# A change to a kernel

A Trainium2 kernel in Tile. Each change is traced through the code before it is run; then its result is given, and at the end why.

## The inputs

From the reference program:

~~~python
D_MODEL = 2048
BATCH = 1
SEQ = 256
DEPTH = 1
CHUNK = 64
EPS = 1e-6
PLE_DIM = 256
POOL_WINDOWS = (2, 4, 8, 16)
POOL_WIDTH = D_MODEL // 2
POOL_GROUP_DIM = POOL_WIDTH // len(POOL_WINDOWS)
SGU_BLOCK = 128
SGU_GROUPS = 8
SGU_WIDTH = D_MODEL // 2
SGU_GROUP_DIM = SGU_WIDTH // SGU_GROUPS
N_IN = POOL_WIDTH + 2 * SGU_WIDTH
N_EXPERT_GROUPS = 4
EXPERTS_PER_GROUP = 8
N_EXPERTS = N_EXPERT_GROUPS * EXPERTS_PER_GROUP
TOP_K_EXPERT = 2
D_EXPERT = D_MODEL // 4
MOE_BLOCK_ROWS = 256
kernel_name = "hybrid_pool_sgu_hmoe_block"
_drawn_inputs = setup_inputs
def setup_inputs(seed: int = 0) -> dict:
    key = jax.random.key(seed)
    ks = jax.random.split(key, 32)
    L, D = DEPTH, D_MODEL
    def nrm(k, shape, fan_in):
        return jax.random.normal(k, shape, jnp.float32) * (fan_in ** -0.5)
    def gain(k, shape):
        return 1.0 + 0.02 * jax.random.normal(k, shape, jnp.float32)
    def bias(k, shape, scale=0.02):
        return scale * jax.random.normal(k, shape, jnp.float32)
    return {
        "x": jax.random.normal(ks[0], (BATCH, SEQ, D), jnp.float32),
        "p": jax.random.normal(ks[1], (DEPTH, BATCH, SEQ, PLE_DIM), jnp.float32),
        "g_mix": gain(ks[2], (L, D)),
        "w_in": nrm(ks[3], (L, D, N_IN), D),
        "w_pool": nrm(ks[4], (L, len(POOL_WINDOWS), POOL_GROUP_DIM, POOL_GROUP_DIM), POOL_GROUP_DIM),
        "pool_scale": gain(ks[5], (L, POOL_WIDTH)),
        "w_branch_a": nrm(ks[6], (L, POOL_WIDTH, D), POOL_WIDTH),
        "sgu_ln_g": gain(ks[7], (L, SGU_WIDTH)),
        "sgu_ln_b": bias(ks[8], (L, SGU_WIDTH)),
        "w_spatial": nrm(ks[9], (L, SGU_GROUPS, SGU_BLOCK, SGU_BLOCK), SGU_BLOCK),
        "b_spatial": gain(ks[10], (L, SGU_GROUPS, SGU_BLOCK)),
        "w_branch_b": nrm(ks[11], (L, SGU_WIDTH, D), SGU_WIDTH),
        "w_merge_gate": nrm(ks[12], (L, D, 2 * D), D),
        "b_merge_gate": bias(ks[13], (L, 2 * D)),
        "w_out": nrm(ks[14], (L, D, D), D),
        "g_ffn": gain(ks[15], (L, D)),
        "w_router_group": nrm(ks[16], (L, D, N_EXPERT_GROUPS), D),
        "b_router_group": bias(ks[17], (L, N_EXPERT_GROUPS), 0.01),
        "w_router_expert": nrm(ks[18], (L, N_EXPERT_GROUPS, D, EXPERTS_PER_GROUP), D),
        "b_router_expert": bias(ks[19], (L, N_EXPERT_GROUPS, EXPERTS_PER_GROUP), 0.01),
        "w_exp_gate": nrm(ks[20], (L, N_EXPERTS, D, D_EXPERT), D),
        "w_exp_up": nrm(ks[21], (L, N_EXPERTS, D, D_EXPERT), D),
        "w_exp_down": nrm(ks[22], (L, N_EXPERTS, D_EXPERT, D), D_EXPERT),
        "g_ple": gain(ks[23], (L, D)),
        "w_ple_gate": nrm(ks[24], (L, D, D), D),
        "b_ple_gate": bias(ks[25], (L, D)),
        "w_ple_up": nrm(ks[26], (L, PLE_DIM, D), PLE_DIM),
        "g_final": gain(ks[27], (D,)),
    }
def setup_inputs(seed=0):
    import zlib
    import numpy as np
    out = dict(_drawn_inputs(seed))
    spreads = {}
    factors = {'pool_scale': 3.132,
     'sgu_ln_g': 7.834,
     'sgu_ln_b': 4.728,
     'b_spatial': 4.494,
     'b_merge_gate': 3.975,
     'g_ffn': 3.009,
     'b_router_group': 6.767,
     'b_router_expert': 4.432,
     'g_ple': 8.0,
     'b_ple_gate': 8.0,
     'g_final': 2.822}
    for name, (base, spread) in spreads.items():
        noise = np.random.default_rng([zlib.crc32(name.encode()), seed]).standard_normal(out[name].shape)
        drawn = base * np.exp(spread * noise) if base else spread * noise
        out[name] = __import__('jax').numpy.asarray(drawn.astype(out[name].dtype))
    for name, factor in factors.items():
        out[name] = (out[name] * factor).astype(out[name].dtype)
    return out
~~~

## The kernel

This version passes the check below. Parts that the changes do not touch are left out, as marked.

~~~python
from collections import deque
import concourse.bass as bass
import concourse.tile as tile
from concourse import mybir
from concourse.bass import ds
F32 = mybir.dt.float32
F32R = mybir.dt.float32r
I32 = mybir.dt.int32
BF16 = mybir.dt.bfloat16
AF = mybir.ActivationFunctionType
OP = mybir.AluOpType
AX = mybir.AxisListType.X
D = 2048
T = 256
EPS = 1e-6
# ... lines 16 to 31 stand in the diff
        self.free = deque()
        self.todo = deque()
        self.ready = deque()
        self.wanted = 0
        self.kept = deque()
        self.passing = []
        self.retiring = False
    def want(self, src, shape):
        self.todo.append((src, shape))
    def pump(self, parts=1):
        while self.free and self.todo:
# ... lines 43 to 53 left out
            self.ready.append((page, view))
    def add(self, *pages, parts=1):
        for page in pages:
            passing = any(page is q for q in self.passing)
            if passing and self.retiring:
                continue
            if self.wanted and not passing:
                self.wanted -= 1
                self.kept.append(page)
            else:
                self.free.append(page)
        self.pump(parts)
    def keep(self, n):
        self.wanted += n
    def claim(self):
        return self.kept.popleft()
    def take(self):
        return self.ready.popleft()
class Flow:
    def __init__(self, nc, pool, bg, bufs=4, look=3):
        self.nc, self.bg = nc, bg
        self.bufs, self.look = bufs, look
        self.hi = [pool.tile([128, 512], F32R, name=f"whi{i}") for i in range(bufs)]
        self.lo = [pool.tile([128, 512], F32R, name=f"wlo{i}") for i in range(bufs)]
        self.n = 0
        self.fifo = deque()
    def push(self, src, mm, after=None):
# ... lines 81 to 83 left out
        hi, lo = self.hi[i], self.lo[i]
        nc.scalar.activation(hi, src, AF.Copy)
        nc.vector.tensor_tensor(lo, src, hi.bitcast(F32), op=OP.subtract)
        self.fifo.append((hi, lo, mm, after))
        if self.bg:
            self.bg.popleft()()
        while len(self.fifo) > self.look:
            self.pop()
    def pop(self):
        hi, lo, mm, after = self.fifo.popleft()
        mm(hi, lo)
        if after:
            after()
    def flush(self):
        while self.fifo:
            self.pop()
def body(tc, x, p, g_mix, w_in, w_pool, pool_scale, w_branch_a, sgu_ln_g, sgu_ln_b, w_spatial,
         b_spatial, w_branch_b, w_merge_gate, b_merge_gate, w_out, g_ffn, w_router_group,
         b_router_group, w_router_expert, b_router_expert, w_exp_gate, w_exp_up, w_exp_down,
# ... lines 103 to 105 left out
    mm = nc.tensor.matmul
    V_, S_, P_ = nc.vector, nc.scalar, nc.gpsimd
# ... lines 108 to 111 left out
    psum = tc.alloc_tile_pool(name="psum", bufs=1, space=bass.MemoryType.PSUM)
    PS = [psum.tile([128, 512], F32, name=f"ps{i}") for i in range(8)]
    cst = tc.alloc_tile_pool(name="cst", bufs=1, side="left")
    base = tc.alloc_tile_pool(name="base", bufs=1, side="left")
    pages = [base.tile([128, 2048], F32, name=f"page{i}") for i in range(N_BASE)]
    X = pages[:2]
    pg_ws, pg_wp, pg_pm, pg_t = pages[2:6]
    st = Stream(nc)
    bg = deque()
    def ple_pages(q):
        c0, w = CHUNKS[q]
        wg = w_ple_gate[0, c0:c0 + w].rearrange("(k p) c -> p k c", p=128)
        cols = 1024 if w == 256 else 512
# ... lines 125 to 131 stand in the diff
            st.want(kp(wi, j, c0, 512), (4, 512))
    for c in range(4):
        for c0 in (0, 2048):
            for j in range(4):
                st.want(kp(wm, j, c0 + 512 * c, 512), (4, 512))
            if c == 0:
                st.want(bcast(b_merge_gate, D, c0).rearrange("p (a b) -> p a b", a=1), (1, D))
        for w in (w_branch_a, w_branch_b):
            for j in range(2):
                st.want(kp(w[0], j, 512 * c, 512), (4, 512))
    for c in range(4):
        for j in range(4):
            st.want(kp(w_out[0], j, 512 * c, 512), (4, 512))
    for P in range(NP):
        if P == PPLE:
            for c in range(2):
                st.want(kp(w_ple_up[0], 0, 1024 * c, 1024, 2), (2, 1024))
        for w in (w_exp_gate, w_exp_up):
# ... lines 150 to 169 stand in the diff
    flow = Flow(nc, spl, bg)
    wk = tc.alloc_tile_pool(name="wk", bufs=1, side="left", reuse_waits="tile")
    V = [wk.tile([128, 1024], F32, name=f"v{b}") for b in range(2)]
    A = [wk.tile([128, 1024], F32, name=f"a{b}") for b in range(2)]
    U = [wk.tile([128, 1024], F32, name=f"u{b}") for b in range(2)]
    lnb = wk.tile([128, 2, 1024], F32, name="lnb")
    rt = tc.alloc_tile_pool(name="rt", bufs=1, side="right", reuse_waits="tile")
    hT = [rt.tile([128, 512], F32R, name=f"hT{k}") for k in range(16)]
    zT = [rt.tile([128, 512], F32R, name=f"zT{k}") for k in range(8)]
    gT = [rt.tile([128, 512], F32R, name=f"gT{k}") for k in range(8)]
# ... lines 180 to 186 left out
    at = 0
    for name, v, n in (("gmix", g_mix[0], 16), ("pscale", pool_scale[0], 8), ("gffn", g_ffn[0], 16),
                       ("gple", g_ple[0], 16), ("bs", b_spatial[0], 8)):
        S_.dma_start(VR[at:at + n, :], v if name == "bs" else v.rearrange("(r c) -> r c", c=128))
        rows[name] = at
        at += n
    VT = cst.tile([128, at], F32, name="VT")
# ... lines 194 to 203 left out
    ident = cst.tile([128, 128], F32, name="ident")
    V_.tensor_scalar(ident, jp, 0.0, None, op0=OP.is_equal)
    tri = cst.tile([128, 128], BF16, name="tri")
    V_.tensor_scalar(tri, jp, 0.0, None, op0=OP.is_gt)
# ... lines 208 to 212 left out
    def keep_warm(n):
        for i in range(n):
            nc.tensor.transpose(PS[4][:, 0:128], ident, ident)
    keep_warm(WARM[0])
    nc.tensor.transpose(PS[7][:, 0:16], VR[0:16, :], ident[0:16, 0:16])
    V_.tensor_copy(VT[:, 0:16], PS[7][:, 0:16])
    keep_warm(WARM[1])
    def vectors():
        nc.tensor.transpose(PS[7][:, 0:at], VR[0:at, :], ident[0:at, 0:at])
        V_.tensor_copy(VT[:, 16:at], PS[7][:, 16:at])
    iot = cst.tile([128, 2, CAP], F32, name="iot")
    P_.iota(iot, pattern=[[WIN, 2], [1, CAP]], base=0, channel_multiplier=0, allow_small_or_imprecise_dtypes=True)
    pid = cst.tile([128, NP], F32, name="pid")
    for h in range(2):
        P_.iota(pid[h * 64:(h + 1) * 64, :], pattern=[[2 * WIN, NP]], base=h * WIN,
# ... lines 228 to 232 left out
    qoff = cst.tile([128, NP], F32, name="qoff")
    P_.iota(qoff, pattern=[[2 * WIN, NP]], base=0, channel_multiplier=0, allow_small_or_imprecise_dtypes=True)
    def inv_rms(ss, name, scale=1.0 / D, n=2):
        y = sm(name, [128, n])
        P_.tensor_scalar(y, ss, scale, EPS, op0=OP.mult, op1=OP.add)
        P_.tensor_tensor(y, y, mhalf[:, 0:n], op=OP.pow)
        return y
    def vmax(dst, src):
        V_.tensor_reduce(dst, src, axis=AX, op=OP.max)
    def vsum(dst, src):
        V_.tensor_reduce(dst, src, axis=AX, op=OP.add)
    def split_to(dst, src, scale=None):
        if scale is None:
            S_.activation(dst[:, 0:T], src, AF.Copy)
            V_.tensor_tensor(dst[:, T:], src, dst[:, 0:T].bitcast(F32), op=OP.subtract)
        else:
            S_.activation(dst[:, 0:T], src, AF.Copy, scale=scale)
            V_.scalar_tensor_tensor(dst[:, T:], src, scale, dst[:, 0:T].bitcast(F32),
                                    op0=OP.mult, op1=OP.subtract)
    def transposes(ps, src, c):
        for b in range(2):
            nc.tensor.transpose(ps[:, b * 128:b * 128 + 128], src[b][:, c * 128:c * 128 + 128], ident)
    misc_n = [0]
    def misc():
        misc_n[0] += 1
        return PS[6 + misc_n[0] % 2]
# ... lines 259 to 263 left out
    def unit(act, evac):
# ... lines 265 to 268 left out
        banks = PS[2 * i], PS[2 * i + 1]
# ... lines 270 to 315 left out
    def sumsq(b, c):
        cs = slice(c * 512, c * 512 + 512)
# ... lines 318 to 342 left out
    def evac_gelu(dst, c):
        def f(b, banks):
            S_.activation(dst[b][:, c * 512:(c + 1) * 512], banks[b], AF.Gelu_apprx_tanh, scale=r0[:, b:b + 1])
        return f
    def ln(b):
# ... lines 348 to 354 left out
        def norm():
            V_.tensor_scalar(V[b], V[b], mv[:, 0:1], small[f"rl{b}"][:, 0:1], op0=OP.subtract, op1=OP.mult)
        def aff(i, h):
            hs = slice(h * 512, h * 512 + 512)
            return lambda: V_.tensor_tensor(V[b][:, hs], V[b][:, hs], lnb[:, i, hs], op=(OP.mult, OP.add)[i])
        return [stats, norm] + [aff(i, h) for i in range(2) for h in range(2)]
    def ws_prep(q):
        def f():
            ps = misc()
            for g in range(4):
                nc.tensor.transpose(ps[:, g * 128:(g + 1) * 128], ws_raw[:, 4 * q + g, :], ident)
            S_.activation(wsT[:, 4 * q:4 * q + 4, :], ps.rearrange("p (g t) -> p g t", g=4), AF.Copy)
            V_.memset(wsT[64:128, 4 * q:4 * q + 4, 0:64], 0.0)
        return f
    two = lambda f, banks: [lambda b=b: f(b, banks) for b in range(2)]
    def skew(*chains, step=1):
        def at(t):
            return lambda: [c[t - i * step]() for i, c in enumerate(chains) if 0 <= t - i * step < len(c)]
        return [at(t) for t in range(max(i * step + len(c) for i, c in enumerate(chains)))]
    rest = lambda: None
    bg.extend([rest] * 8 + [vectors] + [rest] * 7)
    bg.append(lambda: V_.tensor_copy(pt[3], jp))
    bg.append(small_inputs)
    for c in range(4):
        for b in range(2):
            bg.append(lambda b=b, c=c: sumsq(b, c))
    bg.append(r0_done)
    for g in range(4):
        bg.extend(pool_matrix(g))
    unit(hT, lambda banks: two(evac_gelu(V, 0), banks))
    bg.extend([ws_prep(0), ws_prep(1)])
    unit(hT, lambda banks: two(evac_gelu(V, 1), banks) + ln(0) + ln(1))
    zr = [[pg_t[:, (2 * i + k) * T:(2 * i + k + 1) * T] for k in range(2)] for i in range(2)]
    def pool_group(g):
        z = zr[g % 2]
        def win(k):
            ps = []
            def f0():
                ps.append(misc()[:, 0:T])
                cs = slice(g * 256 + k * 128, g * 256 + k * 128 + 128)
                mm(ps[0], A[0][:, cs], pm[:, g, 0:2, :], start=True, stop=False, skip_group_check=True)
                mm(ps[0][:, 128:T], A[1][:, cs], pm[:, g, 2, :], start=False, stop=True, skip_group_check=True)
            return [f0, lambda: S_.activation(z[k], ps[0], AF.Copy)]
        def prod(m):
            ps = []
            def f0():
                ps.append(misc()[:, 0:T])
                for k in range(2):
                    mm(ps[0], wp[:, g, k, m * 128:m * 128 + 128], z[k], start=(k == 0), stop=(k == 1))
            return [f0, lambda: split_to(zT[2 * g + m], ps[0], vec("pscale", 2 * g + m))]
        return skew(win(0), win(1)) + skew(prod(0), prod(1))
    def evac_a(c):
        def f(b, banks):
            S_.activation(A[b][:, c * 512:(c + 1) * 512], banks[b], AF.Copy, scale=r0[:, b:b + 1])
        return lambda banks: two(f, banks) + pool_group(2 * c) + pool_group(2 * c + 1)
    for c in range(2):
        unit(hT, evac_a(c))
    def evac_u(c):
        bank = {}
        def prod(b):
            def f():
                ps = bank[b] = misc()
                for i in range(4):
                    g = 4 * c + i
                    mm(ps[:, i * 128:i * 128 + 128], wsT[:, g, :], V[b][:, g * 128:g * 128 + 128], start=True, stop=True)
            return f
        def gate(b, h):
            def f():
                for i in (2 * h, 2 * h + 1):
                    g = 4 * c + i
                    gs = slice(g * 128, g * 128 + 128)
                    V_.scalar_tensor_tensor(U[b][:, gs], bank[b][:, i * 128:i * 128 + 128], vec("bs", g), U[b][:, gs],
                                            op0=OP.add, op1=OP.mult)
            return f
        def tr(k):
            ps = []
            def f():
                ps.append(misc()[:, 0:T])
                transposes(ps[0], U, k)
            return [f, lambda: split_to(gT[k], ps[0])]
        return lambda banks: (two(evac_gelu(U, c), banks) + [prod(0), gate(0, 0), gate(0, 1), prod(1), gate(1, 0), gate(1, 1)]
                              + skew(*[tr(4 * c + i) for i in range(4)], step=2))
    for c in range(2):
        bg.extend([lambda c=c: load_wr(2 * c), lambda c=c: load_wr(2 * c + 1)])
        unit(hT, evac_u(c))
    bg.append(lambda: load_wr(4))
# ... lines 441 to 447 stand in the diff
        def f(b, banks):
            return [lambda: V_.scalar_tensor_tensor(SG[i][b], banks[b], r0[:, b:b + 1],
                                                    bias[i][:, c * 512:(c + 1) * 512], op0=OP.mult, op1=OP.add),
                    lambda: S_.activation(SG[i][b], SG[i][b], AF.Sigmoid)]
        return lambda banks: skew(f(0, banks), f(1, banks))
    def evac_y(c, i):
        def f(b, banks):
            V_.tensor_tensor(SG[i][b], SG[i][b], banks[b], op=OP.mult)
        def add(b):
            V_.tensor_tensor(SG[0][b], SG[0][b], SG[1][b], op=OP.add)
        def tr(k):
            ps = []
            def f():
                ps.append(misc()[:, 0:T])
                transposes(ps[0], SG[0], k)
            return [f, lambda: split_to(MT[4 * c + k], ps[0])]
        return lambda banks: two(f, banks) + ([] if not i else [lambda b=b: add(b) for b in range(2)]
                                              + [rest] + skew(*[tr(k) for k in range(4)], step=2))
    for c in range(4):
# ... lines 467 to 470 left out
        if c == 0:
            drain()
            wk.release()
            mg = tc.alloc_tile_pool(name="mg", bufs=1, side="left", reuse_waits="tile")
            MT.extend(mg.tile([128, 512], F32R, name=f"mT{k}") for k in range(16))
            st.add(pg_ws, pg_wp, pg_pm)
        if c == 1:
            bg.append(wr_gain)
        unit(zT, evac_y(c, 0))
        if c == 3:
            last_y = evac_y(c, 1)
            def end_y(banks):
                nonlocal rt, more
                todo = last_y(banks)
# ... lines 485 to 492 stand in the diff
        else:
            unit(gT, evac_y(c, 1))
    ss1 = sm("ss1", [128, 2, 4])
    lg = PS[7][:, 0:72].rearrange("p (b e) -> p b e", b=2)
    def evac_out(c):
        cs = slice(c * 512, (c + 1) * 512)
        def add(b, banks):
            return [lambda: V_.tensor_tensor(X[b][:, cs], X[b][:, cs], banks[b], op=OP.add),
                    lambda: S_.activation(banks[b], X[b][:, cs], AF.Square, accum_out=ss1[:, b, c:c + 1])]
        def lay(b):
            S_.activation(XP[b].rearrange("t (k p) -> t k p", k=16)[:, :, 32 * c:32 * c + 32],
                          X[b][:, cs].rearrange("t (p k) -> t k p", k=16), AF.Copy)
        def route(i):
            ps = PS[6]
            xr = pg_t[:, i * 512:(i + 1) * 512]
            def tr():
                for kk in range(2):
                    transposes(ps[:, kk * T:kk * T + T], X, 4 * c + 2 * i + kk)
            def copy():
                if i:
                    S_.activation(xr, ps, AF.Copy)
                else:
                    V_.tensor_copy(xr, ps)
            def logits():
                for kk in range(2):
                    k = 4 * c + 2 * i + kk
                    for b in range(2):
                        mm(lg[:, b, :], xr[:, kk * T + b * 128:kk * T + b * 128 + 128], wr[:, k, :],
                           start=(k == 0 and b == 0), stop=(k == 15), skip_group_check=True)
            return [tr, copy, rest, logits]
        def route_half(b):
            ps, xr = PS[6 * b], pg_t[:, b * 512:(b + 1) * 512]
            def tr():
                for kk in range(4):
                    nc.tensor.transpose(ps[:, kk * 128:kk * 128 + 128], X[b][:, (12 + kk) * 128:(13 + kk) * 128], ident)
            def copy():
                if b:
                    V_.tensor_copy(xr, ps)
                else:
                    S_.activation(xr, ps, AF.Copy)
            def logits():
                for kk in range(4):
                    mm(lg[:, b, :], xr[:, kk * 128:kk * 128 + 128], wr[:, 12 + kk, :], start=False, stop=(kk == 3),
                       skip_group_check=True)
            return [tr, copy, logits]
        if c == 3:
            def last(banks):
                (add0, sq0), (add1, sq1) = (add(b, banks) for b in range(2))
                (tr0, copy0, lg0), (tr1, copy1, lg1) = (route_half(b) for b in range(2))
                return [add0, tr0, sq0, copy0, add1, tr1, copy1, sq1, lg0, lg1] + [lambda b=b: lay(b) for b in range(2)]
            return last
        return lambda banks: skew(add(0, banks), add(1, banks)) + skew(route(0), route(1), step=3) + [lambda b=b: lay(b) for b in range(2)]
    for c in range(4):
        unit(MT, evac_out(c))
    flow.flush()
    drain()
# ... lines 549 to 561 stand in the diff
    r1 = inv_rms(ms1, "r1")
    L = sm("L", [128, 2, 36])
    for b in range(2):
        V_.scalar_tensor_tensor(L[:, b, :], lg[:, b, :], r1[:, b:b + 1], rb,
                                op0=OP.mult, op1=OP.add)
    dbg("x1", X)
# ... lines 568 to 576 left out
    def eq(o, x, y):
        V_.tensor_tensor(o, x, y, op=OP.is_equal)
    def times(o, x, y):
        V_.tensor_tensor(o, x, y, op=OP.mult)
# ... lines 581 to 590 left out
    V_.scalar_tensor_tensor(Le2, oh1, -1e30, Le, op0=OP.mult, op1=OP.add)
# ... lines 592 to 600 left out
    V_.tensor_tensor(O, O1, O2, op=OP.add)
    flat = lambda t: t.rearrange("p (b g) e -> p b (g e)", b=2)
    Ob = flat(O)
    rk = PS[6][:, 128:128 + 64].rearrange("p (b e) -> p b e", b=2)
    mm(rk[:, 0, :], tri, Ob[:, 0, :], start=True, stop=True)
    mm(rk[:, 1, :], ones, Ob[:, 0, :], start=True, stop=False)
    mm(rk[:, 1, :], tri, Ob[:, 1, :], start=False, stop=True)
# ... lines 608 to 615 left out
    SQ = sm("SQ", [128, 2, 2, NP])
    def late_routing():
        for i in range(2):
            for b in range(2):
                V_.tensor_scalar(SQ[:, i, b, :], qoff, -1.0, SW[:, i, b:b + 1], op0=OP.mult, op1=OP.add)
        shg = sm("shg", [128, 2, 4])
        V_.tensor_tensor(shg, L[:, :, 0:4], gm[:, :, None].to_broadcast([128, 2, 4]), op=OP.subtract)
# ... lines 623 to 625 left out
        for m, t, o in zip((m1, m2), ms, mt):
# ... lines 627 to 632 left out
        V_.tensor_tensor(de, mt[1], mt[0], op=OP.subtract)
        S_.activation(de, de, AF.Exp)
        w1 = sm("w1", [128, 2])
        V_.tensor_scalar(w1, de, 1.0, None, op0=OP.add)
        V_.reciprocal(w1, w1)
        V_.tensor_tensor(SW[:, 2, :], w1, pg, op=OP.mult)
        V_.tensor_tensor(SW[:, 3, :], SW[:, 2, :], de, op=OP.mult)
        ct = PS[2][:, 0:NE]
        mm(ct, ones, Ob[:, 0, :], start=True, stop=False)
        mm(ct, ones, Ob[:, 1, :], start=False, stop=True)
# ... lines 643 to 646 left out
        for i in range(4):
            for b in range(2):
                mm((C0, C1)[i % 2][:, (i // 2) * T + b * 128:(i // 2) * T + b * 128 + 128],
                   SW[:, i, b:b + 1].to_broadcast([128, 128]), ident, start=True, stop=True)
        for i in range(2):
            S_.activation(ROW[:, i::2, :], (C0, C1)[i].rearrange("p (a t) -> p a t", a=2), AF.Copy)
        return ci
    Y0, Y1, C0, C1, T0, T1 = PS[2:]
    iotf = iot.rearrange("p a b -> p (a b)")
    hpage, X2, pp = [], X, []
    def onehots(s):
        for b in range(2):
            V_.tensor_scalar(OHd[:, b, :], iotf, s(0, b), None, op0=OP.is_equal)
        for b in range(2):
            V_.scalar_tensor_tensor(OHd[:, b, :], iotf, s(1, b), OHd[:, b, :], op0=OP.is_equal, op1=OP.add)
        for b in range(2):
            V_.tensor_scalar(OHd[:, b, :], OHd[:, b, :], r1[:, b:b + 1], None, op0=OP.mult)
    def dispatch(xt, j):
        ps = (T0, T1)[j % 2].rearrange("p (k s) -> p k s", k=4)
        for kk in range(4):
            for b in range(2):
                mm(ps[:, kk, :], XP[b][:, (4 * j + kk) * 128:(4 * j + kk + 1) * 128], OHd[:, b, :],
                   start=(b == 0), stop=(b == 1), skip_group_check=True)
        V_.tensor_tensor(xt[j], ps, gfp[:, 4 * j:4 * j + 4, None].to_broadcast([128, 4, 2 * CAP]), op=OP.mult)
# ... lines 671 to 692 stand in the diff
               skip_group_check=True)
    def take2():
        a, b = st.take(), st.take()
        return (a[0], b[0]), (a[1], b[1])
    def overflow(ci, xt, ht, spare):
        xf = xt[0].rearrange("p k s -> p (k s)")
        rows_of = xf[:, 0:T]
        wt = [spare[:, i * 512:(i + 1) * 512] for i in range(4)]
        n = sm("ovs", [128, 2, 2])
        pw = sm("ovp", [128, 2])
        v = nc.values_load(ci[0:1, 0:1], min_val=0, max_val=T)
        with tc.If(v > CAP):
            for w in range(1, T // CAP):
                V_.tensor_scalar(n, SW[:, 0:2, :], float(-w * CAP), None, op0=OP.add)
                V_.tensor_scalar(pw[:, 0:1], pid[:, 0:1], float(w * CAP), None, op0=OP.add)
                with tc.For_i(0, NP, 1) as P:
# ... lines 709 to 711 left out
                    slot_weights(pw[:, 0:1], pw[:, 1:2])
                    for acc, wx in ((PS[0], w_exp_gate), (PS[1], w_exp_up)):
                        wv = wx[0].rearrange("(q i) (p k) c -> q i k p c", i=2, k=16)
                        for k in range(16):
                            ws = []
                            for i in range(2):
# ... lines 718 to 726 stand in the diff
                        for k in range(4):
                            ws = []
                            for i in range(2):
                                ws.append(wt[(2 * k + i) % 4])
                                nc.sync.dma_start(ws[i], wv[ds(P, 1), i, k, :, cs].rearrange("q p c -> (q p) c"))
                            down(Y0, ht, k, ws)
                        S_.activation(hid, Y0, AF.Copy)
                        for b in range(2):
                            mm((C0, C1)[b], rows_of[:, b * 128:b * 128 + 128], hid, start=True, stop=True)
                            V_.tensor_tensor(X2[b][:, cs], X2[b][:, cs], (C0, C1)[b], op=OP.add)
                    V_.tensor_scalar(n, n, float(-2 * WIN), None, op0=OP.add)
                    V_.tensor_scalar(pw[:, 0:1], pw[:, 0:1], float(2 * WIN), None, op0=OP.add)
    def p_up():
        pr = [hpage[-1][:, 1536 + b * T:1536 + (b + 1) * T] for b in range(2)]
        pT = hpage[-1][:, 1024:1536]
        for b in range(2):
            S_.dma_start(pr[b], p[0, 0, b * 128:(b + 1) * 128, :])
        for k in range(2):
            transposes(C1[:, k * T:(k + 1) * T], pr, k)
        V_.tensor_copy(pT, C1)
        for c in range(2):
            page, view = st.take()
            for h in range(2):
                for b in range(2):
                    for k in range(2):
                        mm((C0, C1)[b], pT[:, k * T + b * 128:k * T + b * 128 + 128],
                           view[:, k, h * 512:(h + 1) * 512], start=(k == 0), stop=(k == 1))
                    S_.activation(pp[b][:, c * 1024 + h * 512:c * 1024 + (h + 1) * 512], (C0, C1)[b], AF.Copy)
            st.add(page)
    onehots(lambda i, b: SW[:, i, b:b + 1])
    dispatch(xT[0], 0)
# ... lines 758 to 766 stand in the diff
            p_up()
        if P == NP - 1:
# ... lines 769 to 774 stand in the diff
                pgs, views = take2()
                for kk in range(4):
                    gate_up(acc, xt, 4 * j + kk, [w[:, kk, :] for w in views])
# ... lines 778 to 783 stand in the diff
                    ci = late_routing()
                if P == 0 and i and not j:
                    xpage.append(st.claim())
                    xT.append([xpage[1][:, q * 512:(q + 1) * 512].rearrange("p (k s) -> p k s", k=4)
                               for q in range(4)])
                if P < NP - 1 and i:
# ... lines 790 to 801 stand in the diff
            late = None
            overflow(ci, xt, hT_of(7), st.kept[0])
# ... lines 804 to 826 stand in the diff
    def sumsq2(q, b):
        c0, w = CHUNKS[q]
        S_.activation((C0, C1)[b][:, 0:w], X2[b][:, c0:c0 + w], AF.Square, accum_out=ss2[:, b, q:q + 1])
    def gx_of(q):
        c0, w = CHUNKS[q]
        for k in range(w // 128):
            ps = (T0, T1)[k // 2][:, k % 2 * T:(k % 2 + 1) * T]
            transposes(ps, X2, c0 // 128 + k)
            split_to(gx[k], ps, vec("gple", c0 // 128 + k))
    def ple(banks, kk, nk, hi, lo, b):
        ah, al = gx[kk][:, b * 128:b * 128 + 128], gx[kk][:, T + b * 128:T + b * 128 + 128]
        mm(banks[b], ah, hi, start=(kk == 0), stop=False, skip_group_check=True)
        mm(banks[b], ah, lo, start=False, stop=False, skip_group_check=True)
        mm(banks[b], al, hi, start=False, stop=(kk == nk - 1), skip_group_check=True)
    def ple_part(q, n):
        ns = slice(n * 512, (n + 1) * 512)
        for b in range(2):
            if q == 0:
                S_.activation(ACC[b][:, ns], PS[b], AF.Copy)
            else:
                V_.tensor_tensor(ACC[b][:, ns], ACC[b][:, ns], PS[b], op=OP.add)
    gate_page = [None, None, 0]
    def ple_push(q, j):
        nk = CHUNKS[q][1] // 128
        n, kk = j // nk, j % nk
        if not gate_page[2]:
            gate_page[0:2] = st.take()
            gate_page[2] = nk * gate_page[1].shape[2] // 512
        at = n * 512 % gate_page[1].shape[2]
        flow.push(gate_page[1][:, kk, at:at + 512],
                  lambda hi, lo: [ple(PS[0:2], kk, nk, hi, lo, b) for b in range(2)],
                  (lambda: ple_part(q, n)) if kk == nk - 1 else None)
        gate_page[2] -= 1
        if not gate_page[2]:
# ... lines 861 to 886 stand in the diff
                for b in range(2):
# ... lines 888 to 908 stand in the diff
    ms2, r2 = sm("ms2", [128, 2]), sm("r2", [128, 2])
    ms3, r3 = sm("ms3", [128, 2]), sm("r3", [128, 2])
    def inv(b, ss, ms, r):
        vsum(ms[:, b:b + 1], ss[:, b, :])
        P_.tensor_scalar(r[:, b:b + 1], ms[:, b:b + 1], 1.0 / D, EPS, op0=OP.mult, op1=OP.add)
        P_.tensor_tensor(r[:, b:b + 1], r[:, b:b + 1], mhalf[:, 0:1], op=OP.pow)
    cb = CHUNKS[LAST][0] // 128
    def gx_half(b):
        for kk in range(2):
            ps, g = (T0, T1)[b][:, kk * 128:kk * 128 + 128], vec("gple", cb + kk)
            h, l = gx[kk][:, b * 128:b * 128 + 128], gx[kk][:, T + b * 128:T + b * 128 + 128]
            S_.activation(h, ps, AF.Copy, scale=g)
            V_.scalar_tensor_tensor(l, ps, g, h.bitcast(F32), op0=OP.mult, op1=OP.subtract)
    def begin(b, n):
        ns = slice(n * 512, (n + 1) * 512)
        t = ACC[b][:, ns]
        if b == 0 and n < 2:
            V_.scalar_tensor_tensor(t, t, r2[:, b:b + 1], bc[0][:, ns], op0=OP.mult, op1=OP.add)
        else:
            S_.activation(t, t, AF.Copy, scale=r2[:, b:b + 1])
            P_.tensor_tensor(t, t, bc[0][:, ns], op=OP.add)
    def ends(b, n):
        ns = slice(n * 512, (n + 1) * 512)
        t, o, ps = ACC[b][:, ns], X2[b][:, ns], PS[4 * b + n]
        r = r2[:, b:b + 1]
        mul = P_ if b and n < 2 else V_
        return [lambda: V_.scalar_tensor_tensor(t, ps, r, t, op0=OP.mult, op1=OP.add),
                lambda: S_.activation(t, t, AF.Sigmoid),
                lambda: mul.tensor_tensor(t, t, pp[b][:, ns], op=OP.mult),
                lambda: V_.tensor_tensor(o, o, t, op=OP.add),
                lambda: S_.activation(t, o, AF.Square, accum_out=ss3[:, b, n:n + 1])]
    def scaled(b, n):
        ns = slice(n * 512, (n + 1) * 512)
        o = X2[b][:, ns]
        V_.scalar_tensor_tensor(o, o, r3[:, b:b + 1], bc[1][:, ns], op0=OP.mult, op1=OP.mult)
        nc.sync.dma_start(out[0, b * 128:(b + 1) * 128, ns], o)
    for b in range(2):
        add_rows(LAST, b)
        for kk in range(2):
            nc.tensor.transpose((T0, T1)[b][:, kk * 128:kk * 128 + 128], X2[b][:, (cb + kk) * 128:(cb + kk + 1) * 128],
                                ident)
    gx_half(0)
    sumsq2(LAST, 0)
    inv(0, ss2, ms2, r2)
    gx_half(1)
    sumsq2(LAST, 1)
# ... lines 955 to 959 left out
    for b in range(2):
        for n in range(4):
            for kk in range(2):
                ple([PS[n], PS[4 + n]], kk, 2, *parts[2 * n + kk], b)
            todo.append(ends(b, n))
# ... lines 965 to 979 left out
    ex.release()
    base.release()
    cst.release()
    fin.release()
    more.release()
    psum.release()
_INS = ['x', 'p', 'g_mix', 'w_in', 'w_pool', 'pool_scale', 'w_branch_a', 'sgu_ln_g', 'sgu_ln_b', 'w_spatial',
        'b_spatial', 'w_branch_b', 'w_merge_gate', 'b_merge_gate', 'w_out', 'g_ffn', 'w_router_group',
        'b_router_group', 'w_router_expert', 'b_router_expert', 'w_exp_gate', 'w_exp_up', 'w_exp_down',
        'g_ple', 'w_ple_gate', 'b_ple_gate', 'w_ple_up', 'g_final']
_OUTS = [((1, 256, 2048), 'float32')]
def kernel(**inputs):
# ... lines 992 to 998 stand in the diff
        arrays[f"in_{name}_dram"] = a
        args.append(nc.dram_tensor(f"in_{name}_dram", a.shape, mybir.dt.from_np(a.dtype), kind="ExternalInput").ap())
    for i, (shape, dtype) in enumerate(_OUTS):
        args.append(nc.dram_tensor(f"out_{i}_dram", shape, mybir.dt.from_np(_np.dtype(dtype)),
                                   kind="ExternalOutput").ap())
    with tile.TileContext(nc) as tc:
# ... lines 1005 to 1008 left out
~~~

## The check

Each version is built for the chip and then run in the instruction-level simulator with its race detector on. The run must end, and the outputs must be finite and agree with the reference within bounds. A version can fail by a data race, a semaphore race, a deadlock, NaN or inf, wrong values, a read of memory that it has not written, or a refusal by the build. The simulator fills memory that was never written with NaN and refuses most reads of bytes that still belong to an earlier tile. Tile gives a tile its slot at its first write; tiles of one tag take their slots in the order in which the code first writes them, while other ready work may be reordered; a deadlock over slots is found when the kernel is built.

## Change 1, to the kernel above

~~~diff
--- before.py
+++ after.py
@@ -16,16 +16,18 @@
 NG, NE = 4, 32
 CAP = 64
 WIN = 256
-N_BASE = 11
+N_BASE = 12
 NP = NE // 2
+FULL = 8
+NL = NP - FULL
 PPLE = 9
 WARM = 12, 12
 ROUTE_WARM = 38, 20
-KEEP = {(0, 0, 2): 2, (3, 0, 2): 1, (5, 0, 2): 1, (8, 0, 2): 2, (11, 0, 2): 1}
+KEEP = {(0, 0, 2): 1, (5, 0, 2): 1, (8, 0, 2): 2, (11, 0, 2): 1}
 CHUNKS = ((0, 512), (512, 512), (1024, 384), (1408, 384), (1792, 256))
 LAST = len(CHUNKS) - 1
-LAST_AT = (8, 10)
-LAST_SPLIT = {9: (0,), 10: (1,), 12: (2, 4), 13: (5, 6), 14: (7, 3)}
+LAST_AT = (4, 5)
+LAST_SPLIT = {4: (0,), 5: (1, 2), 6: (4, 5), 7: (6, 7, 3)}
 class Stream:
     def __init__(self, nc):
         self.nc = nc
@@ -125,7 +127,7 @@
         return [(wg[:, :, c:c + cols], (w // 128, cols)) for c in range(0, D, cols)]
     def push_at(q):
         n = CHUNKS[q - 1][1] // 32
-        return [2 + j * 10 // n for j in range(n)] if q == LAST else [j * NP // n for j in range(n)]
+        return [1 + j * 5 // n for j in range(n)] if q == LAST else [j * NL // n for j in range(n)]
     wi, wm = w_in[0], w_merge_gate[0]
     for c0 in (2048, 2560, 0, 512, 1024, 1536):
         for j in range(4):
@@ -150,20 +152,24 @@
             for j in range(4):
                 for e in (2 * P, 2 * P + 1):
                     st.want(w[0, e].rearrange("(p k) c -> p k c", k=16)[:, 4 * j:4 * j + 4, :], (4, 512))
+                if w is w_exp_gate and j == 1 and 0 < P <= FULL:
+                    for k in range(4):
+                        for e in (2 * P - 2, 2 * P - 1):
+                            st.want(w_exp_down[0, e].rearrange("(p k) c -> p k c", k=4)[:, k:k + 1, :], (1, D))
     for q, (c0, w) in enumerate(CHUNKS):
         gate = ple_pages(q - 1) if q else []
         at = push_at(q)[::CHUNKS[q - 1][1] // 32 // len(gate)] if q else []
-        for P in range(NP):
+        for P in range(FULL, NP):
             if w > 256:
                 for e in (2 * P, 2 * P + 1):
                     st.want(w_exp_down[0, e].rearrange("(p k) c -> p k c", k=4)[:, :, c0:c0 + w], (4, w))
             else:
                 st.want(w_exp_down[0, 2 * P:2 * P + 2].rearrange("e (p k) c -> p e k c", k=4)[:, :, :, c0:c0 + w],
                         (2, 4, w))
-            if P in at:
-                st.want(*gate[at.index(P)])
-            if q == LAST and P in LAST_AT:
-                st.want(*ple_pages(q)[LAST_AT.index(P)])
+            if P - FULL in at:
+                st.want(*gate[at.index(P - FULL)])
+            if q == LAST and P - FULL in LAST_AT:
+                st.want(*ple_pages(q)[LAST_AT.index(P - FULL)])
     for v in (b_ple_gate, g_final):
         st.want(bcast(v, D).rearrange("p (a b) -> p a b", a=1), (1, D))
     spl = tc.alloc_tile_pool(name="spl", bufs=1, side="left", reuse_waits="tile")
@@ -441,7 +447,7 @@
     wr_gain = lambda: V_.tensor_tensor(wr, wr, VT[:, rows["gffn"]:rows["gffn"] + 16, None].to_broadcast([128, 16, 36]),
                                        op=OP.mult)
     more = None
-    MT, XP = [], []
+    MT, XP, yh, yl, hTe, oce = [], [], [], [], [], []
     SG = [[pg_t[:, (2 * i + b) * 512:(2 * i + b + 1) * 512] for b in range(2)] for i in range(2)]
     bias = [None, None]
     def evac_gate(c, i):
@@ -485,8 +491,12 @@
                 rt.release()
                 more = tc.alloc_tile_pool(name="more", bufs=1, side="right", reuse_waits="tile")
                 rt = tc.alloc_tile_pool(name="rt2", bufs=1, side="right", reuse_waits="tile")
-                st.passing = [rt.tile([128, 2048], F32, name=f"pageR{i}") for i in range(6)]
+                st.passing = [rt.tile([128, 2048], F32, name=f"pageR{i}") for i in range(5)]
                 XP.extend(more.tile([128, 2048], F32, name=f"pageM{i}") for i in range(2))
+                yh.extend(more.tile([128, 512], F32R, name=f"yh{i}") for i in range(2))
+                yl.extend(more.tile([128, 512], F32R, name=f"yl{i}") for i in range(2))
+                hTe.extend(more.tile([128, 4, 128], F32, name=f"hTe{i}") for i in range(2))
+                oce.extend(more.tile([128, T], F32R, name=f"oce{i}") for i in range(2))
                 st.add(*bias, *st.passing)
                 return todo
             unit(gT, end_y)
@@ -549,13 +559,13 @@
     mg.release()
     spl.release()
     ex = tc.alloc_tile_pool(name="ex", bufs=1, side="left", reuse_waits="tile")
-    xpage = [ex.tile([128, 2048], F32, name=f"pageT{i}") for i in range(2)]
-    xT = [[t[:, j * 512:(j + 1) * 512].rearrange("p (k s) -> p k s", k=4) for j in range(4)] for t in xpage[:1]]
+    xpage = [ex.tile([128, 2048], F32, name="pageT")]
+    xT = [[t[:, j * 512:(j + 1) * 512].rearrange("p (k s) -> p k s", k=4) for j in range(4)] for t in xpage]
     hid = ex.tile([128, 512], F32, name="hid")
     OHd = ex.tile([128, 2, 2 * CAP], F32, name="OHd")
     ROW = ex.tile([128, 4, T], F32, name="ROW")
     wsl = ex.tile([128, NP], F32, name="wsl")
-    st.add(*[ex.tile([128, 2048], F32, name=f"pageX{i}") for i in range(3)], xpage.pop(), pg_t)
+    st.add(*[ex.tile([128, 2048], F32, name=f"pageX{i}") for i in range(4)], pg_t)
     rw = [hid[:, i * 64:(i + 1) * 64].rearrange("p (a e) -> p a e", a=8) for i in range(6)]
     ms1 = sm("ms1", [128, 2])
     vsum(ms1, ss1)
@@ -671,22 +681,56 @@
     def slot_weights(pidc, dst):
         V_.scalar_tensor_tensor(hid.rearrange("p (a t) -> p a t", a=2), ROW[:, 0:2, :], pidc, ROW[:, 2:4, :],
                                 op0=OP.is_equal, op1=OP.mult, accum_out=dst)
-    def slot_rows(pidc, dst, t):
-        V_.tensor_scalar(t, ROW[:, 0, :], pidc, None, op0=OP.is_equal)
-        V_.scalar_tensor_tensor(dst, ROW[:, 1, :], pidc, t, op0=OP.is_equal, op1=OP.add)
+    def slot_rows(pidc, dst):
+        V_.tensor_scalar(dst, ROW[:, 0, :], pidc, None, op0=OP.is_equal)
+        V_.scalar_tensor_tensor(dst, ROW[:, 1, :], pidc, dst.bitcast(F32), op0=OP.is_equal, op1=OP.add)
     def gate_up(acc, xt, k, ws):
         for i in range(2):
             mm(acc[i * 64:i * 64 + 64, :], xt[k // 4][:, k % 4, i * CAP:(i + 1) * CAP], ws[i],
                start=(k == 0), stop=(k == 15), skip_group_check=True)
-    def hidden(acc, weight):
-        S_.activation(hid, acc[0], AF.Silu)
-        V_.scalar_tensor_tensor(hid, hid, weight, acc[1], op0=OP.mult, op1=OP.mult)
+    hid_k = hid.rearrange("s (k p) -> s p k", k=4)
+    def hidden_gate(acc):
+        S_.activation(hid_k, acc.rearrange("s (p k) -> s p k", k=4), AF.Silu)
+    def hidden_up(acc, weight):
+        V_.scalar_tensor_tensor(hid_k, hid_k, weight, acc.rearrange("s (p k) -> s p k", k=4), op0=OP.mult, op1=OP.mult)
     def hidden_t(dst):
         for k in range(4):
-            nc.tensor.transpose(C0[:, k * 128:k * 128 + 128], hid.rearrange("s (p k) -> s k p", k=4)[:, k, :], ident)
+            nc.tensor.transpose(C0[:, k * 128:k * 128 + 128], hid[:, k * 128:k * 128 + 128], ident)
         S_.activation(dst, C0.rearrange("p (k s) -> p k s", k=4), AF.Copy)
     def hT_of(P):
-        return hpage[P // 4][:, P % 4 * 512:(P % 4 + 1) * 512].rearrange("p (k s) -> p k s", k=4)
+        if P < FULL:
+            return hTe[P % 2]
+        at = (P - FULL) % 4 * 512
+        return hpage[(P - FULL) // 4][:, at:at + 512].rearrange("p (k s) -> p k s", k=4)
+    def split_y(i, y, w):
+        S_.activation(yh[i][:, 0:w], y[:, 0:w], AF.Copy)
+        V_.tensor_tensor(yl[i][:, 0:w], y[:, 0:w], yh[i][:, 0:w].bitcast(F32), op=OP.subtract)
+    YE = PS[2:6]
+    def down_early(P):
+        ht = hT_of(P)
+        for k in range(4):
+            pgs, views = take2()
+            for c in range(4):
+                for i in range(2):
+                    mm(YE[c][i * 64:i * 64 + 64, :], ht[:, k, i * 64:i * 64 + 64], views[i][:, 0, c * 512:(c + 1) * 512],
+                       start=(k == 0), stop=(k == 3), skip_group_check=True)
+            st.add(*pgs)
+        slot_rows(pid[:, P:P + 1], oce[P % 2])
+        for c in range(2):
+            split_y(c, YE[c], 512)
+    def combine_early(P, h):
+        for c in (2 * h, 2 * h + 1):
+            banks = YE[0:2] if c % 2 else (T0, T1)
+            for b in range(2):
+                for y in (yh, yl):
+                    mm(banks[b], oce[P % 2][:, b * 128:b * 128 + 128], y[c % 2], start=(y is yh), stop=(y is yl),
+                       skip_group_check=True)
+            for b in range(2):
+                cs = slice(c * 512, (c + 1) * 512)
+                V_.tensor_tensor(X2[b][:, cs], X2[b][:, cs], banks[b], op=OP.add)
+        if not h:
+            for c in range(2, 4):
+                split_y(c % 2, YE[c], 512)
     def down(y, ht, k, ws):
         for i in range(2):
             mm(y[i * 64:i * 64 + 64, :], ht[:, k, i * 64:i * 64 + 64], ws[i], start=(k == 0), stop=(k == 3),
@@ -718,9 +762,10 @@
                                 ws.append(wt[(2 * k + i) % 4])
                                 nc.sync.dma_start(ws[i], wv[ds(P, 1), i, k].rearrange("q p c -> (q p) c"))
                             gate_up(acc, xt, k, ws)
-                    hidden(PS[0:2], pw[:, 1:2])
+                    hidden_gate(PS[0])
+                    hidden_up(PS[1], pw[:, 1:2])
                     hidden_t(ht)
-                    slot_rows(pw[:, 0:1], rows_of, xf[:, T:2 * T])
+                    slot_rows(pw[:, 0:1], rows_of)
                     wv = w_exp_down[0].rearrange("(q i) (p k) c -> q i k p c", i=2, k=4)
                     for c in range(4):
                         cs = slice(c * 512, (c + 1) * 512)
@@ -758,9 +803,9 @@
     dispatch(xT[0], 1)
     sq = lambda P: (lambda i, b: SQ[:, i, b, P:P + 1])
     late = None
+    accs = PS[0:2]
     for P in range(NP):
-        accs = PS[2 * (P % 2):2 * (P % 2) + 2]
-        if P in (4, 8, 12):
+        if P in (FULL, FULL + 4):
             hpage.append(st.claim())
         if P == PPLE:
             pp = [st.claim() for b in range(2)]
@@ -769,6 +814,7 @@
             st.retiring = True
             st.add(xpage[0])
         xt = xT[P % 2]
+        early = 0 < P <= FULL
         for i, acc in enumerate(accs):
             for j in range(4):
                 st.keep(KEEP.get((P, i, j), 0))
@@ -778,6 +824,11 @@
                 st.add(*pgs)
                 if not i and not j and late:
                     late()
+                if not i and early:
+                    if j == 1:
+                        down_early(P - 1)
+                    elif j > 1:
+                        combine_early(P - 1, j - 2)
                 if P == 0 and not i and j < 2:
                     dispatch(xt, j + 2)
                 if P == 0 and not i and j == 2:
@@ -790,12 +841,10 @@
                     if j == 0:
                         onehots(sq(P + 1))
                     dispatch(xT[(P + 1) % 2], j)
-            if not i and P:
+            if not i:
                 slot_weights(pid[:, P:P + 1], wsl[:, P:P + 1])
-        if P == 0:
-            slot_weights(pid[:, P:P + 1], wsl[:, P:P + 1])
-            hpage.append(st.claim())
-        hidden(accs, wsl[:, P:P + 1])
+                hidden_gate(acc)
+        hidden_up(acc, wsl[:, P:P + 1])
         late = lambda P=P: hidden_t(hT_of(P))
         if P == 6:
             late()
@@ -804,23 +853,20 @@
     late()
     rt.release()
     fin = tc.alloc_tile_pool(name="fin", bufs=1, side="right", reuse_waits="tile")
-    oc2 = [fin.tile([128, 2 * T], F32R, name=f"oc{i}") for i in range(NP // 2)]
-    oc = [oc2[P // 2][:, P % 2 * T:(P % 2 + 1) * T] for P in range(NP)]
-    yh, yl = ([fin.tile([128, 512], F32R, name=f"{n}{i}") for i in range(2)] for n in ("yh", "yl"))
+    oc2 = [fin.tile([128, 2 * T], F32R, name=f"oc{i}") for i in range(NL // 2)]
+    oc = {P: oc2[(P - FULL) // 2][:, P % 2 * T:(P % 2 + 1) * T] for P in range(FULL, NP)}
+    lx = [fin.tile([128, 512], F32R, name=f"lx{i}") for i in range(4)]
     flow = Flow(nc, fin, bg, look=2)
     gx = [fin.tile([128, 512], F32R, name=f"gx{k}") for k in range(4)]
     st.add(xpage[1])
     S_.activation(wsl[:, 0:1], wsl[:, 0:1], AF.Sigmoid)
     ACC = XP
     ss2, ss3 = sm("ss2", [128, 2, 5]), sm("ss3", [128, 2, 4])
-    def split_y(i, w):
-        S_.activation(yh[i][:, 0:w], (Y0, Y1)[i][:, 0:w], AF.Copy)
-        V_.tensor_tensor(yl[i][:, 0:w], (Y0, Y1)[i][:, 0:w], yh[i][:, 0:w].bitcast(F32), op=OP.subtract)
     def combine(P, w):
         for b in range(2):
             for y in (yh, yl):
                 mm((C0, C1)[b][:, 0:w], oc[P][:, b * 128:b * 128 + 128], y[P % 2][:, 0:w],
-                   start=(P == 0 and y is yh), stop=(P == NP - 1 and y is yl), skip_group_check=True)
+                   start=(P == FULL and y is yh), stop=(P == NP - 1 and y is yl), skip_group_check=True)
     def add_rows(q, b):
         c0, w = CHUNKS[q]
         V_.tensor_tensor(X2[b][:, c0:c0 + w], X2[b][:, c0:c0 + w], (C0, C1)[b][:, 0:w], op=OP.add)
@@ -861,26 +907,26 @@
             st.add(gate_page[0])
     last_pages, parts = [], {}
     def last_split(t):
-        hi, lo = ([(oc2[0], oc2[1]), (oc2[2], oc2[3]), (oc2[4], oc2[5]), (gx[3], oc2[6])]
-                  + list(zip(flow.hi, flow.lo)))[t]
+        hi, lo = ([(lx[0], lx[1]), (lx[2], lx[3]), (oc2[0], oc2[1]), (gx[3], gx[2])] + list(zip(flow.hi, flow.lo)))[t]
         n, kk = t // 2, t % 2
         src = last_pages[n // 2][:, kk, n % 2 * 512:n % 2 * 512 + 512]
         S_.activation(hi, src, AF.Copy)
         V_.tensor_tensor(lo, src, hi.bitcast(F32), op=OP.subtract)
         parts[t] = hi, lo
     for q, (c0, w) in enumerate(CHUNKS):
-        for P in range(NP):
+        for P in range(FULL, NP):
             if w > 256:
                 pgs, views = take2()
             else:
                 page, view = st.take()
                 pgs, views = (page,), (view[:, 0], view[:, 1])
+            y = (Y0, Y1)[P % 2]
             for k in range(4):
-                down((Y0, Y1)[P % 2][:, 0:w], hT_of(P), k, [v[:, k, :] for v in views])
+                down(y[:, 0:w], hT_of(P), k, [v[:, k, :] for v in views])
             st.add(*pgs)
             if q == 0:
-                slot_rows(pid[:, P:P + 1], oc[P], OHd.rearrange("p b s -> p (b s)"))
-            if P:
+                slot_rows(pid[:, P:P + 1], oc[P])
+            if P > FULL:
                 combine(P - 1, w)
             elif q:
                 combine(NP - 1, CHUNKS[q - 1][1])
@@ -888,21 +934,22 @@
                     add_rows(q - 1, b)
                 for b in range(2):
                     sumsq2(q - 1, b)
-            split_y(P % 2, w)
+            split_y(P % 2, y, w)
+            s = P - FULL
             if q:
-                for j, at in enumerate(push_at(q)):
-                    if at == P:
-                        ple_push(q - 1, j)
-                if P == 1:
+                if s == 1:
                     if q == LAST:
                         flow.flush()
                     gx_of(q - 1)
+                for j, at in enumerate(push_at(q)):
+                    if at == s:
+                        ple_push(q - 1, j)
             if q == LAST:
-                if P in LAST_AT:
+                if s in LAST_AT:
                     last_pages.append(st.take()[1])
-                if P == 12:
+                if s == 6:
                     flow.flush()
-                for t in LAST_SPLIT.get(P, ()):
+                for t in LAST_SPLIT.get(s, ()):
                     last_split(t)
     combine(NP - 1, CHUNKS[LAST][1])
     bc = [st.take()[0] for i in range(2)]
@@ -992,7 +1039,7 @@
     import numpy as _np
     import concourse.bacc as _bacc
     from concourse.bass_utils import run_bass_kernel_spmd as _run
-    nc = _bacc.Bacc("TRN2", target_bir_lowering=False, num_devices=1)
+    nc = _bacc.Bacc("TRN2", target_bir_lowering=False, num_devices=1, dynamic_dma_scratch_size=1024)
     arrays, args = {}, []
     for name in _INS:
         a = _np.ascontiguousarray(inputs[name])
~~~

### Trace

1. Hunks in order.
- Constants: `N_BASE` 12, `FULL` 8, `NL` 8, and new `KEEP`, `LAST_AT`, `LAST_SPLIT`.
- `push_at`: counts over `NL`.
- Wants: 8 `(1, D)` down pages inside P=1..8; chunk wants only for P=8..15.
- `end_y`: 5 pageR; `more` gains yh, yl, hTe, oce.
- `ex`: one pageT, four pageX.
- Helpers: `slot_rows` in place, `hidden` split, `hid_k`, `hT_of`, `down_early`, `combine_early` (PS[2:8], yh, yl, oce, X2).
- Overflow: new helper calls.
- P loop: accs fixed at PS[0:2], hpage claimed at 8 and 12.
- `fin`: oc2 of 4, lx of 4.
- Last loop: P=8..15, `s`, and gx_of before the pushes.
- Bacc: `dynamic_dma_scratch_size=1024`.

2. Space, by difference from the passing code. Base gains one 8192-byte page and rt2 loses one. `more` gains yh and yl 4 x 2048, hTe 2 x 2048, oce 2 x 1024 = 14336 bytes. `ex` has 1+4 pages, as 2+3 before. `fin` drops from 16384+8192+16384+8192 = 49152 to oc2 8192 + lx 8192 + flow 16384 + gx 8192 = 40960, matching five pageR. The largest growth in any phase is 14336 bytes; the first phase grows by 8192. Does the space exist? The Trainium skill's SBUF page counts 16 KiB taken for DMA-descriptor scratch; a scratch of 1024 returns 15360. 14336 < 15360. The printed DMAs are issued from scalar and sync, which need no SBUF ring. The pump's own DMA line is left out, so its queue is not judged.

3. Stream order, MoE part. At P=1, wants are gate j=0, gate j=1 (4 pages), then k=0..3 for experts 0 and 1. Takes: `take2()` at j=0 and j=1, then `down_early(0)` with four `take2()`. Equal. At P=8, `0 < P <= FULL` holds on both sides, with experts 14 and 15 for `down_early(7)`. At P=9 there are no down pages; the two ple_up pages come first and `p_up()` takes them first. Equal.

4. Kept pages. KEEP gives 1 at P=0, 1 at 5, 2 at 8, 1 at 11. Claims: xpage at P=0 i=1 j=0, hpage at 8, pp twice at 9, hpage at 12. Could the page returned at P=0 j=2 be a passing one, leaving `kept` empty? At `end_y`, seven non-bias pages are in flight (6+3-2), then come bias0, bias1, R0..R4. That makes a cycle of 14. With 16 w_out wants, MoE wants 0..4 fall on the third to seventh pages of the cycle, 5 and 6 on the bias pages, 7..11 on R0..R4. P=0 j=2 takes wants 4 and 5, neither passing, so one is kept before the claim. For the overflow, `st.kept[0]` after P=6 is the page kept at P=5, unclaimed until P=8. From P=8 j=2 to P=9, 12 pages return and only 5 pages are passing, so two are kept.

5. Retiring. Total pages are 6+3+5+4+1 = 19, less 5 claimed = 14 circulating. P=15 takes 16, so every pageR is taken inside P=15 and dropped before `rt.release()`. The last loop then has 14-5+2 = 11 pages, enough for two down pages, a gate page and two held last pages.

6. Hidden layout. `hid_k` is `"s (k p) -> s p k"`, so hid column 128k+p receives acc column 4p+k. `hidden_t` transposes `hid[:, k*128:k*128+128]`, giving partition p, block k, row 4p+k. Down weights `"(p k) c -> p k c"` put row 4p+k on partition p. They agree. `hidden_up` reads one PSUM tensor and one SBUF tensor, which is legal for VectorE.

7. Lifetime of hid. `slot_weights` uses hid as scratch at the end of i=0, then `hidden_gate(acc)` writes it. Is anything pending in hid then? `late()` for P-1 read it at i=0, j=0. During i=1, onehots and dispatch write OHd and xT. At P=0, ROW comes from `late_routing` at i=0 j=2, before slot_weights. Closed by the `if not i:` placement after the j loop.

8. hTe and overflow. P=5 fills hTe[1] at P=6 j=0, and `down_early(5)` reads it at P=6 j=1. After P=6, `late()` fills hTe[0], then overflow scribbles on `hT_of(7)` = hTe[1], already spent. At P=7, late is None and `down_early(6)` reads hTe[0]. xt = xT[0] is the spent operand there; xT[1] holds P=7's. hpage[0] at P=9 is used by `p_up` in columns 1024..2047, which belong to P=10 and 11, not yet written.

9. PSUM in an early trip. PS[0] holds the open gate group; `down_early` writes PS[2..5], C0 having been read by hidden_t's copy. Its two i groups share a bank at partitions 0-63 and 64-127. The Trainium skill's PSUM page makes `first_mm` clear only the bank and the quadrants written, so i=1's start leaves i=0's sums alone. Splits of c=0 and c=1 fill yh/yl[0] and [1].
`combine_early` h=0: c=0 goes to PS[6], PS[7]; c=1 goes to PS[2], PS[3]. Does this overwrite unsplit rows? Those two banks held c=0 and c=1, both split. PS[4], PS[5] are split at the end of h=0, after both y pairs were read. h=1: c=2 to PS[6..7] and c=3 to PS[2..3], after the adds read them. dispatch reuses T0/T1 only at i=1. Tile orders each same-bank pair.

10. X2 is X. Does the early add disturb dispatch? dispatch reads XP, written by `lay`, so it does not. `oce[P % 2]` is written whole by `tensor_scalar` before the in-place second op, whose input is exactly its output range; both matmul operands are F32R. In overflow dst is F32, and the bitcast keeps its size.

11. Last-loop order. With n=16, push_at is 0,0,1,1,..7,7 and gate pages are at 0,2,4,6. With n=12 it is 0,0,1,2,2,3,4,4,5,6,6,7, pages at j=0,3,6,9, again s=0,2,4,6. For LAST it is 1,1,1,2,2,3,3,3,4,4,5,5, pages at 1,2,3,4. At s=4: down, gate (j=9), last page; the wants have the same order.

12. Pushes at s=0 now precede `gx_of` at s=1. Could a matmul see the wrong gx? look=2. At q=1 two entries wait and none pops. At q=2 and 3 two old entries remain; the two s=0 pushes pop exactly those, reading the old gx, and the two new ones wait. `gx_of` runs, then push 3 pops the first new one. At LAST the flush precedes gx_of and pushes start afterwards. The order closes exactly, with no slack.

13. LAST_SPLIT. t=0 at s=4 uses lx. At s=5, t=2 overwrites oc2[0], oc2[1] (P=8..11); combine(11) ran at P=12 and combine(12) at P=13 uses oc2[2]. At s=6 flush precedes flow.hi/lo use. At s=7, t=3 overwrites gx[3], gx[2]; the pushes for chunk 3 are flushed and `gx_half` uses gx[0], gx[1] only. All eight t occur once, and last_pages[1] exists from s=5 for t=4..7.

14. Combine across chunks: `start=(P == FULL and y is yh)` opens at 8 and closes at 15. Boundary combine(15) reads y[1] before `split_y(0)` at P=8. Experts of P=0..7 are added once by the early path and P=8..15 once here, so no row is lost or doubled.

15. Weighing: no fault found. The riskiest new accesses are the s=0 pushes before gx_of, closed by look=2 together with the moved `gx_of(q - 1)`, and the early combine into PS[2:4], closed by the split of c=0 and c=1 at the end of `down_early`. What remains is the space margin of 1024 bytes and the unseen pump lines. The forecast is a pass.

Verdict before the run: it passes the check (chance of passing: 86 in 100).

### Result

The version passed the check. It also gave the right result on a Trainium2 chip.

## Why change 1 passed

A near version read memory that it had not written, or went out of bounds:

~~~text
RuntimeError: Attempt to read data for sbuf tensor gx0_7422 (id: 171) accessed memory that's potentially conflicting with
  - pageR4_3027 (line 494, 
~~~

From that version to this one:

~~~diff
--- before.py
+++ after.py
@@ -938,11 +938,11 @@
             s = P - FULL
             if q:
+                if s == 1:
+                    if q == LAST:
+                        flow.flush()
+                    gx_of(q - 1)
                 for j, at in enumerate(push_at(q)):
                     if at == s:
                         ple_push(q - 1, j)
-                if s == (0 if q == LAST else 1):
-                    if q == LAST:
-                        flow.flush()
-                    gx_of(q - 1)
             if q == LAST:
                 if s in LAST_AT:
~~~

The place easiest to break is the first pass with `q` = 1. `push_at(1)` now gives 0,0,1,1,…,7,7, because 16 pushes fall over `NL` = 8 trips. The flow has `look=2`, and `push` pops `while len(self.fifo) > self.look`. The two pushes at `s` = 0 only wait. The third push, at `s` = 1, pops the first entry, whose `ple` reads `gx[0]`. In this version `gx_of(q - 1)` stands before the push loop at `s == 1`, so `gx[0]` is written first.

The near version called `gx_of` after the pushes. Its third push therefore traced a matmul on `gx[0]` that no earlier line had written, in `fin` space taken over from `rt`. The message names `gx0` against `pageR4`, a page of the released `rt2` pool. That the reader was this first popped matmul is likely, since the message does not print the instruction.

The kernel before the change also ran `gx_of` after the push loop. It was protected by one push per trip: only two entries stood in the fifo at `P` = 1, and two do not exceed `look`.

For `q` = 2 and 3 the two pushes at `s` = 0 pop exactly the two old entries, which still need the old `gx`. For `LAST`, `flow.flush()` comes before `gx_of` and the pushes start at `s` = 1. The deciding rules come from the code; the refusal of stale bytes comes from the check.

The trace in hindsight. The forecast was right. Step 12 decided it: it counted the fifo against `look=2` at each chunk and found that `gx_of` must stand before the third push at `q` = 1 to 3, and after the second at `q` = 2 and 3. The near version's message bears this out for `q` = 1. The result settles the space doubt of steps 2 and 15: the build accepted 14336 bytes of growth with the smaller DMA scratch. Step 2 guessed that the argument counts bytes and that the default is the full 16 KiB; the exact margin of 1024 bytes is not shown by any run. The unseen pump lines also caused no failure. The chip run, stated separately, gave the right result too.

To carry over. When a loop with a look-ahead queue is shortened so that more pushes fall in each trip, count the queue length at the trip that writes the operand shared by the delayed work: old entries must pop before that write and new ones after it.
